# A change to a kernel

A Trainium2 kernel in Tile. Each change is traced through the code before it is run; then its result is given, and at the end why.

## The inputs

From the reference program:

~~~python
D_MODEL = 1024
BATCH = 1
SEQ = 1024
DEPTH = 2
CTX_LEN = 256
GRID_W = 64
N_MIXERS = 3
HEAD_DIM = 64
N_HEADS = D_MODEL // HEAD_DIM
N_KV_HEADS = max(1, N_HEADS // 4)
NA_WIN_H = 8
NA_WIN_W = 16
NA_QCOLS = 16
NA_KCOLS = NA_QCOLS + NA_WIN_W
SWA_RADIUS = 128
Q_BLOCK = 128
ROPE_THETA = 10000.0
D_FF = ((8 * D_MODEL // 3 + 127) // 128) * 128
CONV_W = 3
RMS_EPS = 1e-6
NEG_INF = -1e30
N_LAYERS_NA = (DEPTH + N_MIXERS - 1) // N_MIXERS
N_LAYERS_SWA = (DEPTH + N_MIXERS - 2) // N_MIXERS
N_LAYERS_GA = (DEPTH + N_MIXERS - 3) // N_MIXERS
kernel_name = 'hybrid_na_swa_axial_gqa_convffn_trunk'
_drawn_inputs = setup_inputs
def setup_inputs(seed: int = 0) -> dict:
    key = jax.random.key(seed)
    ks = iter(jax.random.split(key, 32))
    d = D_MODEL
    qkv_na = d + 2 * N_HEADS * HEAD_DIM
    qkv_gqa = d + 2 * N_KV_HEADS * HEAD_DIM
    def nrm(shape, scale):
        return scale * jax.random.normal(next(ks), shape, jnp.float32)
    return {
        'x': nrm((BATCH, SEQ, d), 1.0),
        'c': nrm((BATCH, d), 1.0),
        'ctx': nrm((BATCH, CTX_LEN, d), 1.0),
        'c_ctx': nrm((d,), 1.0),
        'w_mod': nrm((DEPTH, d, 6 * d), 0.5 * d ** -0.5),
        'b_mod': nrm((DEPTH, 6 * d), 0.02),
        'g_attn': 1.0 + nrm((DEPTH, d), 0.02),
        'g_ffn': 1.0 + nrm((DEPTH, d), 0.02),
        'na_w_qkv': nrm((N_LAYERS_NA, d, qkv_na), d ** -0.5),
        'na_g_q': 1.0 + nrm((N_LAYERS_NA, HEAD_DIM), 0.02),
        'na_g_k': 1.0 + nrm((N_LAYERS_NA, HEAD_DIM), 0.02),
        'na_rpb': nrm((N_LAYERS_NA, N_HEADS, 2 * NA_WIN_H - 1, 2 * NA_WIN_W - 1), 0.5),
        'na_w_o': nrm((N_LAYERS_NA, d, d), d ** -0.5),
        'swa_w_qkv': nrm((N_LAYERS_SWA, d, qkv_gqa), d ** -0.5),
        'swa_g_q': 1.0 + nrm((N_LAYERS_SWA, HEAD_DIM), 0.02),
        'swa_g_k': 1.0 + nrm((N_LAYERS_SWA, HEAD_DIM), 0.02),
        'swa_sink': nrm((N_LAYERS_SWA, N_HEADS), 0.5),
        'swa_w_o': nrm((N_LAYERS_SWA, d, d), d ** -0.5),
        'ga_w_qkv': nrm((N_LAYERS_GA, d, qkv_gqa), d ** -0.5),
        'ga_g_q': 1.0 + nrm((N_LAYERS_GA, HEAD_DIM), 0.02),
        'ga_g_k': 1.0 + nrm((N_LAYERS_GA, HEAD_DIM), 0.02),
        'ga_w_o': nrm((N_LAYERS_GA, d, d), d ** -0.5),
        'ffn_w_up': nrm((DEPTH, d, 2 * D_FF), d ** -0.5),
        'ffn_conv_w': nrm((DEPTH, CONV_W, 2 * D_FF), CONV_W ** -0.5),
        'ffn_conv_b': nrm((DEPTH, 2 * D_FF), 0.02),
        'ffn_w_down': nrm((DEPTH, D_FF, d), D_FF ** -0.5),
    }
def setup_inputs(seed=0):
    import zlib
    import numpy as np
    out = dict(_drawn_inputs(seed))
    spreads = {}
    factors = {'g_attn': 8.0,
     'g_ffn': 6.342,
     'na_g_q': 8.0,
     'na_g_k': 8.0,
     'na_rpb': 6.385,
     'swa_g_q': 8.0,
     'swa_g_k': 8.0,
     'swa_sink': 8.0,
     'ffn_conv_b': 6.86}
    for name, (base, spread) in spreads.items():
        noise = np.random.default_rng([zlib.crc32(name.encode()), seed]).standard_normal(out[name].shape)
        drawn = base * np.exp(spread * noise) if base else spread * noise
        out[name] = jnp.asarray(drawn.astype(out[name].dtype))
    for name, factor in factors.items():
        out[name] = (out[name] * factor).astype(out[name].dtype)
    return out
~~~

## The kernel

This version passes the check below. Parts that the changes do not touch are left out, as marked.

~~~python
import math
from contextlib import ExitStack
import numpy as np
import concourse.bass as bass
import concourse.tile as tile
from concourse import mybir
from concourse.masks import make_identity
from concourse._compat import with_exitstack
F32 = mybir.dt.float32
F32R = mybir.dt.float32r
AF = mybir.ActivationFunctionType
ALU = mybir.AluOpType
AX = mybir.AxisListType
P = 128
D = 1024
KT = 8
T = 1024
TC = 256
NTOK = T + TC
NT = NTOK // P
H = 16
HP = 8
DH = 64
FF = 2816
FT = FF // P
NKV = 4
# ... lines 27 to 31 left out
    def __init__(self):
        self.jobs = []
    def add(self, gen, rank=0):
        self.jobs.append((rank, gen))
        self.jobs.sort(key=lambda j: j[0])
    def tick(self, n=1):
        for _ in range(n):
# ... lines 39 to 49 left out
class InOrder:
    on = False
    def __init__(self, tc, eng):
        self.tc, self.eng, self.last = tc, eng, None
    def __getattr__(self, name):
        f = getattr(self.eng, name)
        def call(*a, **k):
            r = f(*a, **k)
            if InOrder.on and self.last is not None:
                self.tc.add_manual_dep(r.ins, self.last, mybir.DependencyInfo(
# ... lines 60 to 67 left out
    def __init__(self, caps):
        self.caps = caps
        self.ops = []
        self.writer, self.readers = {}, {}
        self.turns = {}
        self.held = []
    def op(self, eng, dur, fn, reads=(), writes=(), key=0.0, acq=(), rel=()):
        engs = [(eng, dur)] if isinstance(eng, str) else list(zip(eng, dur))
        i = len(self.ops)
        deps = set()
        for r in reads:
            if r in self.writer:
                deps.add(self.writer[r])
            self.readers.setdefault(r, []).append(i)
        for w in writes:
            if w in self.writer:
                deps.add(self.writer[w])
            deps.update(self.readers.get(w, ()))
            self.writer[w], self.readers[w] = i, []
        deps.discard(i)
        turn = []
        for c in {(tag, tok[0]) for tag, tok, _ in acq}:
            turn.append((c, self.turns.get(c, 0)))
            self.turns[c] = turn[-1][1] + 1
        self.ops.append(dict(engs=engs, fn=fn, key=(key, i), deps=deps, acq=acq, rel=rel, turn=turn, w=list(writes)))
# ... lines 93 to 108 left out
        for tag, tok, uses in self.held:
            live[tag].append([tok, uses, 0.0])
        order = []
# ... lines 112 to 138 left out
        done = 0
# ... lines 140 to 204 left out
def trunk_kernel(ctx, tc, xperm, xseq, cc, wmod, bmod, gnorm, na_wqkv, na_gq, na_gk, na_bias, na_wo,
# ... lines 206 to 208 left out
    act, dve, pool, pe, dma = [InOrder(tc, e) for e in (nc.scalar, nc.vector, nc.gpsimd, nc.tensor, nc.sync)]
    cpool = ctx.enter_context(tc.tile_pool(name="const", bufs=1))
    tiny = ctx.enter_context(tc.tile_pool(name="tiny", bufs=2))
    hpool = ctx.enter_context(tc.tile_pool(name="hpool", bufs=2))
    rpool = ctx.enter_context(tc.tile_pool(name="rpool", bufs=3))
    wring = ctx.enter_context(tc.tile_pool(name="wring", bufs=WBUFS))
# ... lines 215 to 220 stand in the diff
    dve.memset(cpad, 0.0)
    dma.dma_start(cpad[:, :, 0:2], cc)
    idf = cpool.tile([P, P], F32, name="idf")
    make_identity(nc, idf)
# ... lines 225 to 234 left out
    modc = cpool.tile([P, 2, 2, 6, 8], F32, name="modc")
# ... lines 236 to 239 left out
    W = Weave()
    def split(dst_hi, dst_lo, src):
        act.activation(dst_hi, src, AF.Copy)
        dve.tensor_tensor(out=dst_lo, in0=src, in1=dst_hi.bitcast(F32), op=ALU.subtract)
    def mod_finish(l, v, acc, alloc):
# ... lines 245 to 248 left out
        for r in range(2):
            src = tp[:, :256].rearrange("p (s g q) -> p g s q", s=2, g=4)[:, :, :, r]
            dst = modc[:, l, r, v, :].rearrange("p (g s) -> p g s", s=2)
# ... lines 252 to 263 left out
    def mod_job(l, v, kt, alloc, wait):
        raw = rpool.tile([P, 1024], F32, tag="raw", name=f"wm{l}{v}{kt}")
        dma.dma_start(raw, wmod[l, kt * P:(kt + 1) * P, v * D:(v + 1) * D])
        for _ in range(wait):
            yield
        acc = alloc()
# ... lines 270 to 280 left out
    def rsqrt_gen(v, n, tag, res, wait=0):
# ... lines 282 to 285 left out
        for _ in range(1 + wait):
# ... lines 287 to 290 left out
    class Norm:
        def __init__(self, x, n, lw, alloc, alloc2=None):
            self.x, self.n, self.lw, self.alloc, self.alloc2 = x, n, lw, alloc, alloc2 or alloc
            self.acc = None
            self.sq = None
            self.done = 0
        def square(self, kt):
            n = self.n
            if kt > 0:
                if kt == 1:
                    self.acc = self.alloc()
                k = kt - 1
                g = k % 4
                pe.matmul(self.acc[32 * g:32 * g + 32, :n], ones[:, :32], self.sq[:, :n],
                          start=(k < 4), stop=(k >= 4), skip_group_check=True)
            if kt < KT:
                self.sq = self.lw.tile([P, 512], F32, tag="sq", name="sq", bufs=2)
                act.activation(self.sq[:, :n], self.x[:, kt, :], AF.Square)
# ... lines 309 to 332 left out
        def apply(self, l, r, which, hi, lo, t0, n):
            sl = slice(t0, t0 + n)
            pend = None
            for kt in range(KT + 1):
# ... lines 337 to 344 left out
                if pend is not None:
                    k, t = pend
                    dve.scalar_tensor_tensor(out=lo[:, k, sl], in0=t[:, :n], scalar=modc[:, l, r, 3 * which, k:k + 1],
                                             in1=hi[:, k, sl].bitcast(F32), op0=ALU.add, op1=ALU.subtract)
                    self.done = k + 1
                pend = nxt
                yield
    def h_tiles(nm, n):
        t = [[hpool.tile([P, KT, 512], F32R, tag=f"h{s}", name=f"{nm}{c}{s}", bufs=2) for s in ("hi", "lo")]
             for c in range(2)]
        if n == 3:
# ... lines 356 to 361 stand in the diff
    def t_pe(n):
        return max(n, 256) / 2400.0
    def t_dve(n):
        return 0.065 + n / 960.0
    def t_act(n):
        return 0.094 + n / 1200.0
    def t_actp(n):
        return 0.051 + n / 1200.0
    def t_pool(n):
        return 0.15 + n / 480.0
# ... lines 372 to 376 left out
    class Slabs:
        def __init__(self, src, engs):
            self.src, self.engs, self.w, self.raw = src, engs, {}, {}
        def load(self, i):
            raw = rpool.tile([P, 1024], F32, tag="raw", name="slab")
            dma.dma_start(raw[:, :768], self.src[i // 4, i % 4])
            self.raw[i] = raw
        def hi(self, i):
            self.w[i] = [a[:, :768] for a in w_pair()]
            act.activation(self.w[i][0], self.raw[i][:, :768], AF.Copy)
        def lo(self, i, e):
            hi, lo = self.w[i]
            ENG[e].tensor_tensor(out=lo, in0=self.raw[i][:, :768], in1=hi.bitcast(F32), op=ALU.subtract)
        def get(self, i):
            return [a.rearrange("p (k c) -> p k c", k=2) for a in self.w[i]]
        def ahead(self, n):
            self.n_ahead = n
            for i in range(n):
                self.load(i)
            for i in range(n):
                self.hi(i)
                self.lo(i, "pool" if i < 2 else "dve")
# ... lines 399 to 404 left out
    def plan_qkv_mm(sc, key, psa, h, tt, slabs, s, J, c0=0, hkey=None):
        hh, hl = h[tt // 4]
        sl = slice((tt % 4) * P, (tt % 4) * P + P)
        for kt in range(KT):
            def mm(e, kt=kt):
                if kt == 0:
                    J["acc"] = psa("mm", F32)
                wh, wl = [a[:, kt % 2, c0:384] for a in slabs.get(4 * s + kt // 2)]
                for i, (a, w) in enumerate(((hh, wh), (hl, wh), (hh, wl))):
                    pe.matmul(J["acc"][:, c0:384], a[:, kt, sl], w, start=(kt == 0 and i == 0),
                              stop=(kt == KT - 1 and i == 2))
# ... lines 416 to 420 left out
        I = J["id"]
# ... lines 422 to 452 left out
    def plan_su(sc, key, I, units, groups, psa, wk, reads, write, n_add):
        J = {}
        K = lambda *a: I + a
# ... lines 456 to 476 left out
        uses = [sum(1 for g in groups if any(u == k for _, _, us in g for u, _ in us)) for k in range(2)]
# ... lines 478 to 522 left out
        for gi, g in enumerate(groups):
# ... lines 524 to 536 left out
            def hi(e, gi=gi, cols=cols):
                J["hi", gi] = wk.tile([P, 512], F32R, tag="pthi", name="pthi", bufs=PTB)
                act.activation(J["hi", gi][:, :cols], J["pt", gi][:, :cols], AF.Copy)
            sc.op("act", t_actp(cols), hi, reads=[K("pt", gi)], writes=[K("hi", gi)], key=key,
                  acq=[("pthi", K("hi", gi), 2)])
            def lo(e, gi=gi, cols=cols):
                J["lo", gi] = wk.tile([P, 512], F32R, tag="ptlo", name="ptlo", bufs=PTB)
                dve.tensor_tensor(out=J["lo", gi][:, :cols], in0=J["pt", gi][:, :cols],
                                  in1=J["hi", gi][:, :cols].bitcast(F32), op=ALU.subtract)
            sc.op("dve", t_dve(cols), lo, reads=[K("pt", gi), K("hi", gi)], writes=[K("lo", gi)], key=key,
                  acq=[("ptlo", K("lo", gi), 1)], rel=[K("pt", gi), K("hi", gi)])
            for part in ("hi", "lo"):
# ... lines 549 to 555 left out
                sc.op("pe", len(g) * t_pe(256), pvm, reads=[K(part, gi)] + [vk for _, vk, _ in g], writes=[K("pv")], key=key,
                      acq=[("pv", K("pv"), 1)] if first == 0 else (),
                      rel=[K(part, gi)] + ([vk for _, vk, _ in g] if part == "lo" else []))
                first += len(g)
        def up(e):
            J["up"] = wk.tile([DH, 256], F32, tag="pvup", name="pvup", bufs=2)
            act.activation(J["up"], J["pv"][DH:P, :256], AF.Copy)
        sc.op("act", t_actp(256), up, reads=[K("pv")], writes=[K("up")], key=key, acq=[("pvup", K("up"), 1)])
# ... lines 564 to 569 stand in the diff
            tc.tile_pool(name="lw0", bufs=2, reuse_waits="tile") as lw, \
            tc.tile_pool(name="ps0", bufs=1, space=PS) as ps:
        norms = []
        xs = {}
        for c in (2, 0, 1):
            t0, n = CH[c]
# ... lines 576 to 581 left out
        for kt in range(KT):
# ... lines 583 to 587 left out
        def stats(c):
            nm = Norm(xs[c], CH[c][1], lw, lambda: ps.tile([P, 512], F32, tag=f"n{c}", name="nps", bufs=1))
# ... lines 590 to 594 left out
        for c in (2, 0, 1):
            W.add(stats(c))
            W.drain()
        for kt in range(KT):
            for v in range(2):
                mod_mm(accs[v], kt, raws[kt][:, v, :], kt == 0, kt == KT - 1)
        for v in range(2):
            sb = tiny.tile([P, 256], F32, tag="modsb", name="modsb0", bufs=2)
            act.activation(sb, accs[v][:, :256], AF.Copy)
            W.add(mod_finish(0, v, sb, lambda: ps.tile([P, 512], F32, tag="modt", name="modt", bufs=2)))
        W.drain()
        for c, nm in norms:
            W.add(nm.apply(0, int(c == 2), 0, h[c][0], h[c][1], 0, CH[c][1]))
            W.drain()
    fin = ph.enter_context(tc.tile_pool(name="fin0", bufs=1, reuse_waits="tile"))
    wk = ph.enter_context(tc.tile_pool(name="wk0", bufs=2, reuse_waits="tile"))
    ps = ph.enter_context(tc.tile_pool(name="psa0", bufs=1, space=PS, reuse_waits="tile"))
# ... lines 612 to 614 left out
    psa = ps_alloc(ps)
    SBUFS, PTB = 5, 2
# ... lines 617 to 620 left out
    dma.dma_start(gq, na_gq)
    dma.dma_start(gk, na_gk)
    gg = fin.tile([P, DH], F32, name="gg")
    dve.scalar_tensor_tensor(out=gg, in0=gq, scalar=DH ** -0.5, in1=gk, op0=ALU.mult, op1=ALU.mult)
    kkl = fin.tile([P, 2, T], F32R, name="kkl")
    kll = fin.tile([P, T], F32R, name="kll")
    def pair(a):
# ... lines 628 to 633 stand in the diff
    AHEAD, TAILT = 4, 3
    QA = (("dve", "pool"), (0.47, 1.1))
    QB = ("pool", 1.27)
    def plan_na_qkv(n):
        hp, tt = n // NT, ORDER[n % NT]
        key = n + QKEY
        I = ("q0", hp, tt)
        J = dict(id=I)
        K = lambda *a: I + a
        cx = tt >= 8
# ... lines 644 to 646 left out
            J["raw"] = wk.tile([P, 384], F32, tag="qraw", name="qraw", bufs=2)
# ... lines 648 to 661 left out
            ENG[e].tensor_tensor(out=vt[:, :, DH:P], in0=pair(J["raw"][:, 256:384]), in1=vt[:, :, 0:DH].bitcast(F32),
                                 op=ALU.subtract)
# ... lines 664 to 731 left out
    def plan_na_su(n):
        hp, i = divmod(n, 10)
        su, e = (4, 0, 1, 2, 3)[i // 2], i % 2
        key = n + LEAD
        f = F[hp]
        I = ("su0", hp, su, e)
        b = {0: 0, 1: 1, 3: 2}.get(su)
        if b is not None:
            def load(eng):
                b0, b1 = BSEG[b]
                t = wk.tile([P, 640], F32, tag="bias", name="bias", bufs=3)
                dma.dma_start(t[:, :b1 - b0], na_bias[2 * hp + e, :, b0:b1])
                bias[hp, e, b] = t
# ... lines 745 to 747 left out
        reads = [("kkc", hp), ("klc", hp)] + [("q", hp, 2 * su + k) for k in range(2)]
        for k in range(2):
            tt = 2 * su + k
            ch = NA_SEES[tt] if tt < 8 else ()
            def get(tt=tt, ch=ch):
                q = f["q"][tt]
                u = dict(q=q[:, e, :], qh=q[r, e, :], kkc=f["kkc"][:, e, :], klc=f["klc"][r, :], sink=None)
                if tt < 8:
                    ks = slice(ch[0] * P, (ch[-1] + 1) * P)
# ... lines 757 to 767 left out
        if su < 4:
# ... lines 769 to 774 left out
            if k0 + 2 < 8:
                g.append(val(k0 + 2) + ([(1, col(k0 + 1, k0 + 2))],))
            groups.append(g)
        ok = ("osb", hp, su)
        def write(sc, J, K):
            def add(eng):
                if e == 0:
# ... lines 782 to 791 stand in the diff
        key = 9 + 2 * n
        st = {}
        def load(e):
            st["raw"] = rpool.tile([P, 1024], F32, tag="raw", name="wm")
            dma.dma_start(st["raw"], wmod[0, kt * P:(kt + 1) * P, v * D:(v + 1) * D])
        I = ("mod", v, kt)
        sc.op("dma", 1.8, load, writes=[I + ("raw",)], key=key - 4, acq=[("raw", I + ("raw",), 1)])
        def mm(e):
            st["acc"] = psa("pt", F32)
            mod_mm(st["acc"], kt, st["raw"], True, True)
        sc.op("pe", 0.503, mm, reads=[I + ("raw",)], writes=[I + ("acc",)], key=key, acq=[("pt", I + ("acc",), 1)],
              rel=[I + ("raw",)])
        def add(e):
            if kt == 0:
                mod_sum[0, v] = tiny.tile([P, 256], F32, tag="modsb", name="modsb", bufs=2)
                dve.tensor_copy(mod_sum[0, v], st["acc"][:, :256])
            else:
                dve.tensor_tensor(out=mod_sum[0, v], in0=mod_sum[0, v], in1=st["acc"][:, :256], op=ALU.add)
        sc.op("dve", t_dve(256), add, reads=[I + ("acc",)], writes=[("modsum", v)], key=key, rel=[I + ("acc",)])
        if kt == KT - 1:
# ... lines 812 to 818 left out
            sc.op("dve", 0.4, fin_, reads=[("modt", v)], writes=[("modc", v)], key=key, rel=[("modt", v)])
    for hp in range(HP):
        for j in range(4):
            slabs.plan(sc, 4 * hp + j, NT * hp + QKEY, NT)
        for k in range(NT):
            plan_na_qkv(NT * hp + k)
        for k in range(10):
# ... lines 826 to 835 stand in the diff
        lw = ph.enter_context(tc.tile_pool(name=f"lw{l + 1}", bufs=2, reuse_waits="tile"))
        ps = ph.enter_context(tc.tile_pool(name=f"psf{l}", bufs=2, space=PS, reuse_waits="tile"))
        def ps_u(nm):
            return ps.tile([P, 2, 512], F32, tag="u", name=nm, bufs=2)
        def ps_dn():
            return ps.tile([P, 512], F32, tag="dn", name="dn", bufs=2)
        def ps_uc():
            return ps.tile([P, 512], F32, tag="uc", name="uc", bufs=1)
# ... lines 844 to 850 stand in the diff
            if ft < FT:
                pos["a", ft] = len(srcs)
                srcs.append(w_up[l, ft])
            if ft > 0 and ft != FT - 1:
                pos["d", ft - 1] = len(srcs)
                srcs.append(w_down[l, ft - 1])
            if ft < FT:
                pos["g", ft] = len(srcs)
                srcs.append(w_up[l, ft + FT])
# ... lines 860 to 867 stand in the diff
                raw = rpool.tile([P, 1024], F32, tag="raw", name="wraw")
                dma.dma_start(raw, srcs[i])
                wst[i] = raw
                cnt["dma"] += 1
        def w_split(i):
            while cnt["split"] <= min(i, len(srcs) - 1):
                j = cnt["split"]
                w_dma(j + 1)
                a, b = w_pair()
                split(a, b, wst[j])
                wst[j] = (a, b)
# ... lines 879 to 915 stand in the diff
            if h2[c] is None:
                if c < 2:
                    h2[c] = [hpool.tile([P, KT, 512], F32R, tag=f"h{s}", name=f"h2{l}{s}", bufs=2) for s in ("hi", "lo")]
                else:
                    h2[c] = [hpool.tile([P, KT, 256], F32R, tag=f"hc{s}", name=f"h2c{s}", bufs=1) for s in ("hi", "lo")]
            nm.square(KT)
# ... lines 922 to 931 stand in the diff
                m = 0
                for kt in range(KT):
                    ks = slice(kt * P, (kt + 1) * P)
                    for w, o in ((whi, ot[c][0]), (whi, ot[c][1]), (wlo, ot[c][0])):
                        pe.matmul(acc[:, 0, :n], w[:, ks], o[:, kt, :], start=(m == 0), stop=(m == 23))
                        m += 1
                    if kt == 1 and dt > 0:
                        dve.scalar_tensor_tensor(out=X[c][:, dt - 1, :], in0=pacc[:, 0, :n],
                                                 scalar=modc[:, l, int(c == 2), 2, dt - 1:dt], in1=X[c][:, dt - 1, :],
# ... lines 941 to 946 stand in the diff
                        W.tick()
                pacc = acc
                i += 1
            dve.scalar_tensor_tensor(out=X[c][:, KT - 1, :], in0=pacc[:, 0, :n],
                                     scalar=modc[:, l, int(c == 2), 2, KT - 1:KT], in1=X[c][:, KT - 1, :],
                                     op0=ALU.mult, op1=ALU.add)
            nm.square(KT - 1)
# ... lines 954 to 956 left out
        def up_mm(st, part, c, k0):
            whi, wlo = wst[pos["ag"[part], st["ft"]]]
            acc = st["u", part][:, c, :] if c < 2 else st["uc"][:, part * 256:part * 256 + 256]
            for k in (k0, k0 + 1):
                assert nms[c].done > k
                ks = slice(k * P, (k + 1) * P)
# ... lines 963 to 965 left out
        def conv_gen(st, part, which):
            ft = st["ft"]
            w = cv[:, l, ft + part * FT, :]
            if ("U", part) not in st:
                st["U", part] = gp.tile([P, NTOK], F32, tag=f"u{part}", name=f"u{part}", bufs=1)
# ... lines 971 to 976 left out
            for tap, d in ((0, -1), (2, 1)):
                for acc, t0, n in segs:
                    for a in range(0, n, CONV_STEP):
                        lo, hi = max(a, -d), min(a + CONV_STEP, n - max(d, 0))
# ... lines 981 to 1007 left out
        def down_evac(acc, fts, dt, c):
            t0, n = chunks[c]
# ... lines 1010 to 1017 left out
        def down(fts, dt, c):
            t0, n = chunks[c]
            acc = ps_dn()
            ds = slice(dt * P, (dt + 1) * P)
            for ft in fts:
                assert (ft, c) in ready, (l, ft, c, ready)
                whi, wlo = wst[pos["d", ft]]
                hi, lo = G[ft]
# ... lines 1026 to 1030 left out
        def flush():
            while dq:
                down_evac(*dq.pop(0))
        todo = []
        mods = list(mods)
        mi = 0
        nticks = 0
        w_split(pos["g", 0])
# ... lines 1039 to 1045 stand in the diff
                order = [(0, 2), (1, 2), (0, 0), (0, 1), (1, 0), (1, 1)]
            half = len(order) // 2
            for oi, (part, c) in enumerate(order):
                if ("u", part) not in st:
                    st["u", part] = ps_u("u")
                if c == 2 and "uc" not in st:
                    st["uc"] = ps_uc()
                for k0 in range(0, KT, 2):
# ... lines 1054 to 1058 left out
                    if k0 == 2:
                        if oi == 0:
                            w_split(pos["g", ft])
                        elif oi == half:
                            w_split(pos["a", ft + 1] if ft + 1 < FT else pos["d", ft])
                    if k0 == 6 and oi == half - 1 and ft > 0:
                        pass
                    if mods and ft > 0 and nticks % 9 == 0:
                        W.add(mod_job(*mods.pop(0), ps_misc, 8))
                if ft == FT - 1 and c > 0:
                    W.add(conv_gen(st, part, (c - 1,)))
                elif ft < FT - 1 and c == nch - 1:
                    W.add(conv_gen(st, part, range(nch - 1)))
                if oi == half - 1 and ft > 0 and ft < FT - 1:
                    todo += [((ft - 1,), dt, c2) for dt in range(KT) for c2 in range(nch)]
        e, f = FT - 2, FT - 1
        pend = [((e, f), 2), ((e, f), 0), ((e, f), 1)] if nch == 3 else [((e,), 0), ((f,), 0), ((e, f), 1)]
        while todo:
            down(*todo.pop(0))
            W.tick()
        w_split(pos["d", FT - 1])
        if tail:
            tail()
        for fts, c in pend:
            nm = after(X, c, lw, (ps_uc, ps_misc if c == 0 else lambda: ps_u("nps")[:, 0, :]), "norm") if fts[-1] == f and after else None
# ... lines 1084 to 1093 left out
        W.drain()
        return ph, X
    h = sums1 = None
    def after0(X, c, lw, alloc, what):
# ... lines 1098 to 1100 left out
        def gen(nm):
# ... lines 1102 to 1108 left out
                sums1 = rpool.tile([P, 1024], F32, tag="raw", name="sums1")
# ... lines 1110 to 1114 left out
            if c == 0:
                t0 = CH[c][0]
# ... lines 1117 to 1131 left out
    for k in range(2):
        dma.dma_start(rc[:, :, k, :], rope_c)
        dma.dma_start(rs[:, :, k, :], rope_s)
        pool.tensor_tensor(out=rc[:, :, k, :], in0=rc[:, :, k, :],
                           in1=gqk[:, k, :].unsqueeze(1).to_broadcast([P, 8, DH]), op=ALU.mult)
        for a, b in ((0, 32), (32, 0)):
# ... lines 1138 to 1144 stand in the diff
    wk = ph.enter_context(tc.tile_pool(name="wk1", bufs=2, reuse_waits="tile"))
    ps = ph.enter_context(tc.tile_pool(name="psa1", bufs=1, space=PS, reuse_waits="tile"))
    psa = ps_alloc(ps)
    kkl1 = fin.tile([P, T], F32R, name="kkl1")
# ... lines 1149 to 1154 stand in the diff
        K = lambda *a: ("n1",) + a
        key = -100
        for k in range(KT):
            sc.op("x", HREADY / KT, lambda e: None, writes=[("h1", 0, k)], key=key)
        def mp(e):
            B["mp"] = psa("pt", F32)
# ... lines 1161 to 1192 left out
            def load(e, j=j):
                B["x", j] = rpool.tile([P, 1024], F32, tag="raw", name="x1")
                dma.dma_start(B["x", j], x_dram[:, KT * n + 2 * j * n:KT * n + 2 * (j + 1) * n])
# ... lines 1196 to 1212 left out
    def plan_sw_qkv(n):
        g, tt = n // NT, ORDER[n % NT]
        key = n / NT * 16 + QKEY1
        odd = g % 2
        lat = tt < 8
        I = ("q1", g, tt)
        J = dict(id=I)
        K = lambda *a: I + a
# ... lines 1221 to 1224 left out
            J["raw"] = wk.tile([P, 384], F32, tag="qraw", name="qraw", bufs=2)
# ... lines 1226 to 1238 left out
            ENG[e].tensor_tensor(out=vt[:, DH:P], in0=J["raw"][:, 320:384], in1=vt[:, 0:DH].bitcast(F32), op=ALU.subtract)
# ... lines 1240 to 1299 left out
        def kev(e):
            if tt == ORDER[0]:
                f["kkc"] = fin.tile([P, TC], F32R, tag="kkc", name="kkc", bufs=2)
            dst = kkl1[:, tt * P:(tt + 1) * P] if lat else f["kkc"][:, (tt - 8) * P:(tt - 7) * P]
# ... lines 1304 to 1310 left out
        if lat:
            def trq(e):
                J["pt"] = psa("pt", F32R)
                for i in range(4):
                    pe.transpose(J["pt"][:, i * P:(i + 1) * P], J["st"][:, i, :], idr)
            sc.op("pe", 0.22, trq, reads=[K("qh"), K("ql")], writes=[K("pt")], key=key, acq=[("pt", K("pt"), 1)],
                  rel=[K("st")])
            def qev(e):
# ... lines 1319 to 1324 stand in the diff
        key = n + LEAD1
        f = F1[g]
        lo, hi = max(j - 1, 0), min(j + 1, 7)
        ks = slice(lo * P, (hi + 1) * P)
        odd = g % 2
        I = ("su1", g, j, pr)
        units = []
        for k in range(2):
# ... lines 1333 to 1338 left out
            units.append(dict(nl=(hi - lo + 1) * P, sink=1, get=get, mask_key=[], rel_c=[("q", g, j), ("kkc", g)],
                              rel_l=[("q", g, j)]))
        reads = [("q", g, j), ("kkc", g), ("kl", odd, 8)]
        reads += [("kk", t) for t in range(lo, hi + 1)] + [("kl", odd, t) for t in range(lo, hi + 1)]
        lst = [(8, 0), (9, P)] + [(b, TC + (b - lo) * P) for b in range(lo, hi + 1)]
        lst = [(lambda t=t: f["v"][t], ("v", g, t), [(0, c), (1, c)]) for t, c in lst]
        ok = ("osb", g, j // 4, pr)
# ... lines 1346 to 1360 stand in the diff
        sc.hold("w", ("w", i), NT)
    plan_norm1()
    for g in range(NKV):
        for j in range(4):
            if 4 * g + j >= slabs.n_ahead:
                slabs.plan(sc, 4 * g + j, 16 * g + QKEY1 if g else -200, NT)
        for k in range(NT):
# ... lines 1368 to 1377 stand in the diff
    r = np.arange(16)
    for kb in (0, 1, 2, 6, 7):
        qr, qc = np.repeat(r, 8), np.tile(np.arange(8), 16) + kb * 8
        kr = np.concatenate([np.repeat(r, 8) for _ in NA_SEES[kb]])
# ... lines 1382 to 1384 left out
        ok = (kr >= rs[:, None]) & (kr < rs[:, None] + 8) & (kc >= cs[:, None]) & (kc < cs[:, None] + 16)
# ... lines 1386 to 1397 left out
def _lay_x(x, ctx):
    parts = []
    for a in (x[:512], x[512:], ctx):
        parts.append(a.T.reshape(KT, P, -1).transpose(1, 0, 2).reshape(P, -1))
    return np.ascontiguousarray(np.concatenate(parts, axis=1))
# ... lines 1403 to 1405 left out
def layout(i):
    i = {k: np.asarray(v) for k, v in i.items()}
    x, cx = i["x"][0], i["ctx"][0]
# ... lines 1409 to 1448 left out
def build(arrays):
    import concourse.bacc as _bacc
    nc = _bacc.Bacc("TRN2", target_bir_lowering=False, num_devices=1, dynamic_dma_scratch_size=64)
    args = [nc.dram_tensor(f"in_{n}_dram", arrays[n].shape, mybir.dt.from_np(arrays[n].dtype), kind="ExternalInput").ap()
            for n in _INS]
    args.append(nc.dram_tensor("out_0_dram", (P, KT, T), F32, kind="ExternalOutput").ap())
# ... lines 1455 to 1464 left out
~~~

## The check

Each version is built for the chip and then run in the instruction-level simulator with its race detector on. The run must end, and the outputs must be finite and agree with the reference within bounds. A version can fail by a data race, a semaphore race, a deadlock, NaN or inf, wrong values, a read of memory that it has not written, or a refusal by the build. The simulator fills memory that was never written with NaN and refuses most reads of bytes that still belong to an earlier tile. Tile gives a tile its slot at its first write; tiles of one tag take their slots in the order in which the code first writes them, while other ready work may be reordered; a deadlock over slots is found when the kernel is built. The race detector takes semaphore waits and drains, with what follows from them, as order. Queue order serves between TensorE's matmuls and transposes, except in the row-tile case below; on another engine it does not order a compute instruction's write after an earlier compute instruction's read, whatever the distance. It also counts as data races, when nothing orders them, two engines on one PSUM bank and 32-partition quadrant, reads included; two matmuls from different row tiles of one tiling mode into one bank and quadrant; and two Pool instructions in which different Q7 cores both read or both write the same 16 partitions, the cores being counted from each operand's start partition. A wait on an engine's compute instruction covers its earlier compute instructions. Most reads of SBUF or PSUM bytes last written under another tensor's name are refused, padding included.

## Change 1, to the kernel above

~~~diff
--- before.py
+++ after.py
@@ -215,6 +215,7 @@
     dpool = ctx.enter_context(tc.tile_pool(name="dram", bufs=1, space=bass.MemoryType.DRAM))
     o_dram = [dpool.tile([HP, P, NTOK], F32, name="o_dram0"), dpool.tile([HP, P, T], F32, name="o_dram1")]
     x_dram = dpool.tile([P, KT * T], F32, name="x_dram")
+    c_dram = dpool.tile([P, KT * TC], F32, name="c_dram")
     def w_pair():
         return [wring.tile([P, 1024], F32R, tag=t, name=t) for t in ("whi", "wlo")]
     cpad = cpool.tile([P, KT, 32], F32, name="cpad")
@@ -356,6 +357,7 @@
             t.append([hpool.tile([P, KT, 256], F32R, tag=f"hc{s}", name=f"{nm}c{s}", bufs=1) for s in ("hi", "lo")])
         return t
     CH = [(0, 512), (512, 512), (1024, 256)]
+    WG0, WG1 = 5, 5
     CONV_STEP, CONV_YIELD = 1024, True
     ORDER = (8, 9, 0, 1, 2, 3, 4, 5, 6, 7)
     ENG = dict(pe=pe, act=act, dve=dve, pool=pool, dma=dma)
@@ -564,6 +566,64 @@
         write(sc, J, K)
     WL0 = (("dve", "pool"), (0.87, 1.75))
     WL1 = ("pool", 1.75)
+    class Pair:
+        def __init__(self, tiles):
+            self.tiles = tiles
+        def __getitem__(self, i):
+            p, k, t = i
+            return self.tiles[k // 4][p, k % 4, t]
+    class Oproj:
+        def __init__(self, sc, l, c, n, psa, gate, c_gate, w_gate):
+            self.sc, self.l, self.c, self.n, self.psa, self.gate, self.c_gate, self.w_gate = sc, l, c, n, psa, gate, c_gate, w_gate
+            self.ot, self.acc, self.w, self.raw = {}, {}, {}, {}
+        def o_tiles(self, c):
+            if c not in self.ot:
+                if c == 2:
+                    self.ot[2] = [hpool.tile([P, KT, 256], F32R, tag=f"hc{s}", name=f"oc{s}", bufs=1) for s in ("hi", "lo")]
+                else:
+                    for k in range(2):
+                        self.ot[k] = [hpool.tile([P, KT, 512], F32R, tag=f"h{s}", name=f"o{k}{s}", bufs=2)
+                                      for s in ("hi", "lo")]
+            return self.ot[c]
+        def split(self, c, name, n, src, dst, key, reads, rel):
+            sc = self.sc
+            def hi(e):
+                act.activation(dst(self.o_tiles(c)[0]), src(), AF.Copy)
+            def lo(e):
+                ENG[e].tensor_tensor(out=dst(self.ot[c][1]), in0=src(), in1=dst(self.ot[c][0]).bitcast(F32), op=ALU.subtract)
+            g = self.c_gate if c == 2 else self.gate
+            sc.op("act", t_act(n), hi, reads=reads + g, writes=[("oh",) + name], key=key, rel=rel)
+            sc.op(("pool", "dve"), (t_pool(n), t_dve(n)), lo, reads=reads + [("oh",) + name], writes=[("ol",) + name], key=key,
+                  rel=rel)
+        def weights(self, i, src, key, uses):
+            sc = self.sc
+            def load(e):
+                self.raw[i] = rpool.tile([P, 1024], F32, tag="raw", name="woraw")
+                dma.dma_start(self.raw[i], src)
+            def hi(e):
+                self.w[i] = w_pair()
+                act.activation(self.w[i][0], self.raw[i], AF.Copy)
+            def lo(e):
+                ENG[e].tensor_tensor(out=self.w[i][1], in0=self.raw[i], in1=self.w[i][0].bitcast(F32), op=ALU.subtract)
+            r = ("woraw", i)
+            sc.op("dma", 1.8, load, reads=self.w_gate, writes=[r], key=key, acq=[("raw", r, 2)])
+            sc.op("act", t_act(1024), hi, reads=[r], writes=[("woh", i)], key=key, acq=[("w", ("wo", i), uses)], rel=[r])
+            sc.op(("pool", "dve"), (2.28, 1.13), lo, reads=[r, ("woh", i)], writes=[("wol", i)], key=key, rel=[r])
+        def project(self, dt, key, parts, evac):
+            sc, n = self.sc, self.n
+            I = ("oa", dt)
+            for kt in range(KT):
+                def mm(e, kt=kt):
+                    if kt == 0:
+                        self.acc[dt] = self.psa("mm", F32)
+                    ks = slice(kt * P, (kt + 1) * P)
+                    hi, lo = self.ot[self.c]
+                    for i, (w, o) in enumerate(((0, hi), (0, lo), (1, hi))):
+                        pe.matmul(self.acc[dt][:, :n], self.w[dt][w][:, ks], o[:, kt, :], start=(kt == 0 and i == 0),
+                                  stop=(kt == KT - 1 and i == 2))
+                sc.op("pe", 3 * t_pe(n), mm, reads=[("woh", dt), ("wol", dt)] + parts[kt] + self.gate, writes=[I], key=key,
+                      acq=[("mm", I, 1)] if kt == 0 else (), rel=[("wo", dt)])
+            evac(dt, I)
     ph = ExitStack()
     slabs = Slabs(na_wqkv, WL0)
     with tc.tile_pool(name="x0", bufs=1, reuse_waits="tile") as xp, \
@@ -628,6 +688,9 @@
         return a.rearrange("p (e d) -> p e d", d=DH)
     F = {}
     sc = Sched(CAPS)
+    op0 = Oproj(sc, 0, 2, TC, psa, [("q0", HP - 1, tt, "acc") for tt in range(NT)],
+                [("q0", HP - 1, tt, "acc") for tt in (8, 9)], [("q0", HP - 1, WG0, "acc")])
+    OKEY = 1000
     LEAD, QKEY = 6.0, 0.0
     LEAD1, QKEY1 = 7.0, 0.0
     HREADY, NREADY = 10.0, 2.0
@@ -782,10 +845,20 @@
                     f["o", su] = wk.tile([P, 256], F32, tag="osb", name="osb", bufs=2)
                 dve.tensor_tensor(out=f["o", su][e * DH:(e + 1) * DH], in0=J["pv"][0:DH, :256], in1=J["up"], op=ALU.add)
             sc.op("dve", t_dve(256), add, reads=[K("up"), K("pv")], writes=[ok], key=key,
-                  acq=[("osb", ok, 1)] if e == 0 else (), rel=[K("pv"), K("up")])
-            if e == 1:
+                  acq=[("osb", ok, 1 if hp < HP - 1 else 2 if su == 4 else 4)] if e == 0 else (), rel=[K("pv"), K("up")])
+            if e == 0:
+                return
+            if hp < HP - 1:
                 sc.op("dma", 0.6, lambda eng: dma.dma_start(o_dram[0][hp, :, su * 256:(su + 1) * 256], f["o", su]),
-                      reads=[ok], key=key, rel=[ok])
+                      reads=[ok], writes=[("od", hp, su)], key=key, rel=[ok])
+            elif su == 4:
+                op0.split(2, (2, hp), 256, lambda: f["o", su], lambda a: a[:, hp, :], key, [ok], [ok])
+            else:
+                for c in range(2):
+                    op0.split(c, (c, hp, su), 128,
+                              lambda c=c: f["o", su].rearrange("p (k r c) -> p r k c", k=2, r=16)[:, 8 * c:8 * c + 8],
+                              lambda a: a[:, hp, :].rearrange("p (r k c) -> p r k c", r=8, k=8)[:, :, 2 * su:2 * su + 2],
+                              key, [ok], [ok])
         plan_su(sc, key, I, units, groups, psa, wk, reads, write, 1)
     def plan_mod(n):
         v, kt = 2 + n // 8, n % 8
@@ -826,10 +899,51 @@
             plan_na_su(10 * hp + k)
     for n in range(32):
         plan_mod(n)
+    def plan_oproj0():
+        C = {}
+        for j, (a, b) in enumerate(((0, 4), (4, 7))):
+            def load(e, j=j, a=a, b=b):
+                C[j] = rpool.tile([P, 4, TC], F32, tag="raw", name="craw")
+                dma.dma_start(C[j][:, :b - a], o_dram[0][a:b, :, T:].rearrange("k p t -> p k t"))
+            sc.op("dma", 1.8, load, reads=[("od", k, 4) for k in range(a, b)] + op0.gate, writes=[("craw", j)], key=OKEY + j,
+                  acq=[("raw", ("craw", j), 2)])
+            op0.split(2, (2, "j", j), 256 * (b - a), lambda j=j, n=b - a: C[j][:, :n], lambda x, a=a, b=b: x[:, a:b, :],
+                      OKEY + j, [("craw", j)], [("craw", j)])
+        parts = [[(x, 2, "j", int(k > 3)) for x in ("oh", "ol")] for k in range(7)] + [[(x, 2, 7) for x in ("oh", "ol")]]
+        xin = {}
+        def evac(dt, I):
+            def load(e):
+                xin[dt] = wk.tile([P, 384], F32, tag="qraw", name="cx", bufs=2)
+                dma.dma_start(xin[dt][:, :TC], xseq[:, KT * T + dt * TC:KT * T + (dt + 1) * TC])
+            xk = ("cx", dt)
+            sc.op("dma", 0.6, load, reads=[("q0", HP - 1, ORDER[-1], "raw")], writes=[xk], key=OKEY + dt, acq=[("qraw", xk, 1)])
+            def add(e):
+                dve.scalar_tensor_tensor(out=xin[dt][:, :TC], in0=op0.acc[dt][:, :TC], scalar=modc[:, 0, 1, 2, dt:dt + 1],
+                                         in1=xin[dt][:, :TC], op0=ALU.mult, op1=ALU.add)
+            sc.op("dve", t_dve(TC), add, reads=[I, ("modc", 2), xk], writes=[xk], key=OKEY + dt, rel=[I])
+            sc.op("dma", 0.6, lambda e: dma.dma_start(c_dram[:, dt * TC:(dt + 1) * TC], xin[dt][:, :TC]), reads=[xk],
+                  writes=[("cd", dt)], key=OKEY + dt, rel=[xk])
+        for dt in range(KT + 1):
+            op0.weights(dt, na_wo[dt % KT], OKEY + dt, KT)
+            if dt < KT:
+                op0.project(dt, OKEY + dt, parts, evac)
+        R = {}
+        for kt in range(HP - 1):
+            def load(e, kt=kt):
+                R[kt] = rpool.tile([P, T], F32, tag="raw", name="oraw")
+                dma.dma_start(R[kt], o_dram[0][kt, :, :T])
+            r = ("oraw", kt)
+            sc.op("dma", 1.8, load, reads=[("od", kt, su) for su in range(4)] + op0.gate, writes=[r], key=OKEY + 0.5 + kt,
+                  acq=[("raw", r, 4)])
+            for c in range(2):
+                op0.split(c, (c, kt), 512, lambda c=c, kt=kt: R[kt].rearrange("p (k r c) -> p r k c", k=8, r=16)[:, 8 * c:8 * c + 8],
+                          lambda a, kt=kt: a[:, kt, :].rearrange("p (r k c) -> p r k c", r=8, k=8), OKEY + 0.5 + kt, [r], [r])
+    plan_oproj0()
     print('L0 model', sc.run())
     ph.close()
-    def proj_ffn(l, chunks, last, mods, after, tail=None):
+    def proj_ffn(l, chunks, last, mods, after, tail, opj, done_x):
         nch = len(chunks)
+        ot, done = opj.ot, opj.c
         ph = ExitStack()
         gp = ph.enter_context(tc.tile_pool(name=f"gp{l}", bufs=2, reuse_waits="tile"))
         xpool = ph.enter_context(tc.tile_pool(name=f"xf{l}", bufs=1, reuse_waits="tile"))
@@ -844,7 +958,7 @@
         def ps_misc():
             return ps.tile([P, 512], F32, tag="misc", name="misc", bufs=1)
         wo = (na_wo, sw_wo)[l]
-        srcs = [wo[dt] for _ in range(nch) for dt in range(KT)]
+        srcs = [wo[dt] for _ in range(nch - 1) for dt in range(KT)]
         n_wo = len(srcs)
         pos = {}
         for ft in range(FT + 1):
@@ -860,8 +974,8 @@
             if ft == FT - 1:
                 pos["d", ft - 1] = len(srcs)
                 srcs.append(w_down[l, ft - 1])
-        wst = {}
-        cnt = dict(dma=0, split=0)
+        wst = {0: opj.w[KT]}
+        cnt = dict(dma=1, split=1)
         def w_dma(upto):
             while cnt["dma"] < min(upto, len(srcs)):
                 i = cnt["dma"]
@@ -879,37 +993,22 @@
                 cnt["split"] += 1
             w_dma(i + 3)
         X = []
+        w_dma(2)
         for c, (t0, n) in enumerate(chunks):
+            if c in done_x:
+                X.append(done_x[c])
+                continue
             x = xpool.tile([P, KT, n], F32, name=f"x{l}_{c}")
             X.append(x)
-        ot = h_tiles(f"o{l}", nch)
-        def x_load(c):
+        todo_x = [(c, k) for c in range(min(nch, 2)) if c not in done_x for k in range(0, KT, 2)]
+        def x_load(c, k):
             t0, n = chunks[c]
-            dma.dma_start(X[c], (xseq, x_dram)[l][:, KT * t0:KT * (t0 + n)].rearrange("p (k t) -> p k t", k=KT))
-        def o_load(kt):
-            raw = rpool.tile([P, T], F32, tag="raw", name="oraw")
-            dma.dma_start(raw, o_dram[l][kt, :, :T])
-            for c in range(2):
-                hi, lo = ot[c][0][:, kt, :], ot[c][1][:, kt, :]
-                if l == 0:
-                    src = raw.rearrange("p (k r c) -> p r k c", k=8, r=16)[:, 8 * c:8 * c + 8]
-                    hi, lo = [a.rearrange("p (r k c) -> p r k c", r=8, k=8) for a in (hi, lo)]
-                else:
-                    src = raw[:, 512 * c:512 * (c + 1)]
-                split(hi, lo, src)
-        w_dma(1)
-        for kt in range(KT):
-            o_load(kt)
-            if kt == 1:
-                x_load(0)
-                w_split(0)
-        x_load(1)
-        if nch == 3:
-            x_load(2)
-            for k in range(0, KT, 4):
-                raw = rpool.tile([P, 4, TC], F32, tag="raw", name="oraw")
-                dma.dma_start(raw, o_dram[l][k:k + 4, :, T:].rearrange("k p t -> p k t"))
-                split(ot[2][0][:, k:k + 4, :], ot[2][1][:, k:k + 4, :], raw)
+            src = c_dram if c == 2 else (xseq, x_dram)[l][:, KT * t0:KT * (t0 + n)]
+            dma.dma_start(X[c][:, k:k + 2, :], src[:, k * n:(k + 2) * n].rearrange("p (k t) -> p k t", k=2))
+        x_load(*todo_x.pop(0))
+        for k in range(0, KT, 2):
+            if nch == 3:
+                x_load(2, k)
         h2 = [None] * 3
         nms = {}
         def finish_norm(nm, c):
@@ -922,10 +1021,22 @@
             yield
             yield from nm.rstd()
             yield from nm.apply(l, int(c == 2), 1, h2[c][0], h2[c][1], 0, chunks[c][1])
+        def norm_done(c):
+            nm = nms[c]
+            for k in range(0, KT, 2):
+                nm.square(k)
+                nm.square(k + 1)
+                yield
+            yield from finish_norm(nm, c)
+        for c in range(nch):
+            nms[c] = Norm(X[c], chunks[c][1], lw, ps_uc, ps_misc)
+        W.add(norm_done(done))
         i = 0
         for c in range(nch):
+            if c == done:
+                continue
             n = chunks[c][1]
-            nm = nms[c] = Norm(X[c], n, lw, ps_uc, ps_misc)
+            nm = nms[c]
             for dt in range(KT):
                 whi, wlo = wst[i]
                 acc = ps_u("oacc")
@@ -941,6 +1052,8 @@
                                                  op0=ALU.mult, op1=ALU.add)
                     if kt == 2:
                         w_split(i + 1)
+                        if todo_x:
+                            x_load(*todo_x.pop(0))
                     if kt == 4 and dt > 0:
                         nm.square(dt - 1)
                     if kt % 2:
@@ -1039,7 +1152,7 @@
         for ft in range(FT):
             st = dict(ft=ft)
             if ft == 0:
-                order = [(p, c) for c in range(nch) for p in range(2)]
+                order = [(p, c) for c in ((0, 2, 1) if nch == 3 else (0, 1)) for p in range(2)]
             else:
                 order = [(p, c) for p in range(2) for c in range(nch)]
             if ft == FT - 1 and nch == 3:
@@ -1138,7 +1251,7 @@
             pool.tensor_tensor(out=rs[:, :, k, a:a + 32], in0=rs[:, :, k, a:a + 32],
                                in1=gqk[:, k, b:b + 32].unsqueeze(1).to_broadcast([P, 8, 32]), op=ALU.mult)
     slabs = Slabs(sw_wqkv, WL1)
-    ph, X = proj_ffn(0, CH, False, [(1, v, kt) for v in range(6) for kt in range(KT)], after0, lambda: slabs.ahead(AHEAD))
+    ph, X = proj_ffn(0, CH, False, [(1, v, kt) for v in range(6) for kt in range(KT)], after0, lambda: slabs.ahead(AHEAD), op0, {})
     ph.close()
     ph = ExitStack()
     fin = ph.enter_context(tc.tile_pool(name="fin1", bufs=1, reuse_waits="tile"))
@@ -1149,6 +1262,8 @@
     kl2 = fin.tile([P, NTOK], F32R, name="kl2")
     F1 = {}
     sc = Sched(CAPS)
+    op1 = Oproj(sc, 1, 0, 512, psa, [("q1", NKV - 1, tt, "acc") for tt in range(NT)], [],
+                [("q1", NKV - 1, WG1, "acc")])
     def plan_norm1():
         B = dict()
         nt, n = 4, 512
@@ -1319,6 +1434,7 @@
                 q = f["q"][tt] = fin.tile([P, 4, P], F32R, tag="q", name="q", bufs=8)
                 copy(e, q.rearrange("p a b -> p (a b)"), J["pt"].bitcast(F32))
             sc.op("act", t_actp(512), qev, reads=[K("pt")], writes=[qk], key=key, acq=[("q", qk, 8)], rel=[K("pt")])
+    O = {}
     def plan_sw_su(n):
         g, i = divmod(n, 16)
         j, pr = i // 2, i % 2
@@ -1346,15 +1462,20 @@
         def write(sc, J, K):
             def add(e):
                 if j % 4 == 0:
-                    f["o", pr] = wk.tile([P, 512], F32, tag="osb", name="osb", bufs=2)
+                    f["o", pr] = O[j // 4, pr] = wk.tile([P, 512], F32, tag="osb", name="osb", bufs=2)
                 for k in range(2):
                     dve.tensor_tensor(out=f["o", pr][k * DH:(k + 1) * DH, (j % 4) * P:(j % 4 + 1) * P],
                                       in0=J["pv"][0:DH, k * P:(k + 1) * P], in1=J["up"][:, k * P:(k + 1) * P], op=ALU.add)
             sc.op("dve", 2 * t_dve(128), add, reads=[K("up"), K("pv")], writes=[ok], key=key,
-                  acq=[("osb", ok, 1)] if j % 4 == 0 else (), rel=[K("pv"), K("up")])
-            if j % 4 == 3:
-                sc.op("dma", 0.6, lambda e: dma.dma_start(o_dram[1][2 * g + pr, :, (j - 3) * P:(j + 1) * P], f["o", pr]),
-                      reads=[ok], key=key, rel=[ok])
+                  acq=[("osb", ok, 1 if g < NKV - 1 else 2)] if j % 4 == 0 else (), rel=[K("pv"), K("up")])
+            if j % 4 < 3:
+                return
+            kt = 2 * g + pr
+            if g < NKV - 1:
+                sc.op("dma", 0.6, lambda e: dma.dma_start(o_dram[1][kt, :, (j - 3) * P:(j + 1) * P], f["o", pr]),
+                      reads=[ok], writes=[("od", kt, j // 4)], key=key, rel=[ok])
+            else:
+                op1.split(j // 4, (j // 4, kt), 512, lambda: O[j // 4, pr], lambda a: a[:, kt, :], key, [ok], [ok])
         plan_su(sc, key, I, units, [lst[i:i + 2] for i in range(0, len(lst), 2)], psa, wk, reads, write, 2)
     sc.hold("raw", "sums1", 1)
     for i in range(slabs.n_ahead):
@@ -1368,10 +1489,41 @@
             plan_sw_qkv(NT * g + k)
         for k in range(16):
             plan_sw_su(16 * g + k)
+    def plan_oproj1():
+        xt = [None, None]
+        for k in range(2):
+            def load(e, k=k):
+                xt[k] = hpool.tile([P, 4, 512], F32, tag=("hchi", "hclo")[k], name=f"x1_{k}", bufs=1)
+                dma.dma_start(xt[k].rearrange("p k t -> p (k t)"), x_dram[:, 2048 * k:2048 * (k + 1)])
+            sc.op("dma", 3.2, load, reads=op1.gate, writes=[("xc", k)], key=OKEY + k)
+        def evac(dt, I):
+            def add(e):
+                x = xt[dt // 4][:, dt % 4, :]
+                dve.scalar_tensor_tensor(out=x, in0=op1.acc[dt], scalar=modc[:, 1, 0, 2, dt:dt + 1], in1=x,
+                                         op0=ALU.mult, op1=ALU.add)
+            sc.op("dve", t_dve(512), add, reads=[I, ("xc", dt // 4)], writes=[("x", dt)], key=OKEY + dt, rel=[I])
+        R = {}
+        for kt in range(6):
+            def load(e, kt=kt):
+                R[kt] = rpool.tile([P, T], F32, tag="raw", name="oraw")
+                dma.dma_start(R[kt], o_dram[1][kt])
+            r = ("oraw", kt)
+            sc.op("dma", 1.8, load, reads=[("od", kt, k) for k in range(2)] + op1.gate, writes=[r], key=OKEY - 6 + kt,
+                  acq=[("raw", r, 4)])
+            for c in range(2):
+                op1.split(c, (c, kt), 512, lambda c=c, kt=kt: R[kt][:, 512 * c:512 * (c + 1)], lambda a, kt=kt: a[:, kt, :],
+                          OKEY - 6 + kt + 100 * c, [r], [r])
+        parts = [[(x, 0, kt) for x in ("oh", "ol")] for kt in range(KT)]
+        for dt in range(KT + 1):
+            op1.weights(dt, sw_wo[dt % KT], OKEY + dt, KT)
+            if dt < KT:
+                op1.project(dt, OKEY + dt, parts, evac)
+        return xt
+    xt1 = plan_oproj1()
     print("L1 model", sc.run())
     ph.close()
     c1.close()
-    ph, X = proj_ffn(1, CH[:2], True, [], None)
+    ph, X = proj_ffn(1, CH[:2], True, [], None, None, op1, {0: Pair(xt1)})
     ph.close()
 def _na_bias_index():
     tabs = []
~~~

### Trace

**1. Hunks in order.**
- `c_dram`: DRAM tile [128, 2048].
- `WG0, WG1 = 5, 5`: gate indices.
- `Pair`, `Oproj`: new classes. They use hpool tags `hhi/hlo/hchi/hclo`, rpool `raw`, wring `whi/wlo` and PSUM tag `mm`.
- `op0`: created with gates on `("q0", 7, tt, "acc")`.
- Layer 0 `write`: `osb` use counts 1/2/4, key `("od", hp, su)`, and splits straight into the o tiles for hp = 7.
- `plan_oproj0`: context projection, x in a `qraw` tile, result to `c_dram`.
- `proj_ffn`: one fewer chunk of wo, `wst[0]` preset, x loads in pieces, a job `norm_done`, the done chunk skipped.
- ft = 0 `order`: chunks 0, 2, 1 when `nch == 3`.
- Layer 1: `op1`, dictionary `O`, `plan_oproj1` with x tiles in tags `hchi/hclo`, `Pair(xt1)` passed on.

**2. Layer 0 direct splits.** Do the shapes agree? For hp = 7, su = 0, the source `"p (k r c) -> p r k c", k=2, r=16` on 256 columns has c = 8. The slice `8*c:8*c+8` gives [128, 8, 2, 8]. The destination is 512 = 8·8·8, sliced `2*su:2*su+2`, also [128, 8, 2, 8]. For su = 3 the slice is 6:8, the last. The removed loader had k = 8, of which su covers two, so the mapping is the same. Uses: two chunks, each with hi and lo, give 4; su = 4 has one split, 2. Both match the `acq` counts.

**3. Tag slots of the o tiles.** Could an o tile be first written while h is still read? `hhi` has two slots, held by h[0] and h[1]. Each split reads `self.gate`, the acc keys of all ten token tiles of hp 7, which were planned before its su operations. Context splits use tt 8 and 9, the only readers of h[2] in `plan_qkv_mm` through `h[tt // 4]`. The gates put those matmuls earlier in emission, so the slots come free.

**4. Context projection.** For dt = 0, kt = 0..7 each issue three matmuls with N = 256; start is on the first and stop on the last. `rel=[("wo", dt)]` occurs eight times against `uses` = KT = 8. `parts[k]` names "j",0 for k 0..3, "j",1 for 4..6 and (2,7) for 7, covering `x[:, 0:4]`, `x[:, 4:7]` and hp 7. `craw` 1 is written for `:b - a` = 3 rows, and `C[j][:, :n]` reads 3. Evacuation is a VectorE operation with one PSUM and one SBUF tensor, which is legal. `modc[:, 0, 1, 2, dt]` is the former index for c == 2, and `("modc", 2)` is planned by `plan_mod` earlier.

**5. c_dram.** Who writes before `x_load(2, k)`? dt writes columns `dt*256:(dt+1)*256`. The load takes `k*256:(k+2)*256` for k = 0, 2, 4, 6, so all 2048 columns are written first, by tracked DMAs of one DRAM tile.

**6. Weight ring.** `weights(8)` splits `na_wo[0]`; `wst = {0: opj.w[KT]}` hands that pair to i = 0. `cnt` starts at 1/1; `w_dma(2)` loads i = 1, and at kt == 2 `w_split(1)` splits it. For layer 0 i runs 0..15 over 2·8 sources. For layer 1 it runs 0..7. The indices agree.

**7. norm_done against PSUM tag `uc` (one slot).** Does chunk 0's accumulator come while chunk 2's is unfinished? There are four ticks per dt, at odd kt. Ticks 1..4 issue squares 0..7, and tick 5 issues `square(KT)`. Chunk 0's `square(1)`, which allocates, is at dt = 2, kt = 4, after tick 10. So all of chunk 2's statistic matmuls are issued by then. Its accumulator is read in `rstd`, whose lines are left out; no cycle is visible.

**8. Layer 1.** x tiles [128, 4, 512] fp32 are 8192 bytes per partition, like [128, 8, 256]. `x_dram[:, 2048*k:...]` is four kt of 512. `Pair[:, 5, :]` gives `tiles[1][:, 1, :]`. `O[j // 4, pr]` is overwritten by each g, but lambdas of g = 3 use it after the g = 3 add through `[ok]`. The uses of `osb` there are 2. These hold.

**9. The new order at ft = 0, nch = 3.** It is (0,0), (1,0), (0,2), (1,2), (0,1), (1,1). What depends on chunk 2 being last? The unchanged line is:
`elif ft < FT - 1 and c == nch - 1: W.add(conv_gen(st, part, range(nch - 1)))`.
It fires at (0,2) and (1,2), with `which` = 0 and 1. In the last ft, `c > 0` adds `(c - 1,)`: 0 after chunk 1, 1 after chunk 2. So `which` = 0 is the sequence of chunks 0 and 1 in `st["u", part]`, which is 1024 columns in two banks. For ft = 0 the convolution of part 0 is therefore queued before `up_mm(st, 0, 1, ...)` has written `st["u", 0][:, 1, :]`.

**10. Can the queue delay it enough?** Ahead of it stands at most `finish_norm` of chunk 1: one step, the R steps of `rstd`, and nine of `apply`. The tick lines in the ft loop are left out; take r ticks per k0. Layer 1 uses the same code with two chunks. There (0,1) is the third group, and `assert nms[c].done > k` for k = 7 at its k0 = 6 demands about 10 + R ≤ 11r. In layer 0 the convolution of part 0 is added after 12r ticks and chunk 1 of part 0 starts after 16r. By that bound the norm is already finished, leaving about 4r ticks in group (1,2) for the convolution to start. Only an unseen waiting loop could loosen this.

**11. What the read finds.** `conv_gen` takes its PSUM segments in chunks of up to `CONV_STEP` = 1024, so its emitted instruction reads bank 1 of the `u` tile before any instruction writes it. Tile orders by emission, so no dependency on the later matmul exists. Earlier tiles of this tag, `oacc`, wrote only `acc[:, 0, :n]`; bank 1 still holds bytes of an earlier pool's tile, or nothing. The simulator refuses such a read, before a wrong value can be compared. ft ≥ 1 keeps chunk 2 last and is sound.

**12. Weighing.** The o splits, the context projection, the weight hand-over and layer 1 hold on the printed lines. The `uc` slot is a lesser doubt. The fault expected first is the layer 0, ft = 0 convolution reading chunk 1's part of `u` ahead of its matmuls. The forecast is a refused read of memory not written under that tile. The remaining uncertainty is in the unseen tick lines.

Verdict before the run: it reads memory that it has not written, or goes out of bounds (chance of passing: 14 in 100).

### Result

The version read memory that it had not written, or went out of bounds.

~~~text
RuntimeError: Attempt to read data for psum tensor u_11789 (id: 777) accessed memory that's potentially conflicting with
  - mm_10061 (line 674, id: 689)
  - mm_10991 (line 674, id: 753)
~~~

## Trying a fix

Steps 9 and 11 found it: `u_11789` is a `u` tile of layer 0's `ft` = 0, read before its chunk 1 matmuls. The bytes still belong to `mm_10061` and `mm_10991`, likely accumulators of the preceding PSUM pool in that bank, one left beyond the columns of the other. The new `order` fires `c == nch - 1` one chunk early.

~~~diff
--- before.py
+++ after.py
@@ -1181,5 +1181,5 @@
                 if ft == FT - 1 and c > 0:
                     W.add(conv_gen(st, part, (c - 1,)))
-                elif ft < FT - 1 and c == nch - 1:
+                elif ft < FT - 1 and c == order[-1][1]:
                     W.add(conv_gen(st, part, range(nch - 1)))
                 if oi == half - 1 and ft > 0 and ft < FT - 1:
~~~

With three chunks at `ft` = 0, `order[-1][1]` is 1, so each part's convolution is queued after its last group, fifth and sixth as before the change. Elsewhere it equals `nch - 1`. The order 0, 2, 1 stays. The risks are the single `uc` slot, taken at the third group while chunk 1's statistics may still be pending in left-out tick lines, and a later fault that the refused read hid, in layer 1 above all. Passing is likelier than not. Chance of passing: 77 in 100.

The patched version passed the check.

The run confirms that the patched version passes the check, which covers the `uc` slot in the build and layer 1 in the simulator; it was not run on a chip. The patch cures the fault: each part's convolution is queued after both latent chunks, and the order 0, 2, 1 stays. "Elsewhere it equals `nch - 1`" is false in layer 0's last `ft`, where `order[-1][1]` is 1; `ft < FT - 1` keeps that case out. The printed lines show no other place to mend.

## Why change 1 failed

The rule is the checker's: most reads of bytes last written under another tensor's name are refused. Tile takes a read's producers from the writes emitted before it, so the queued convolution cannot wait for matmuls that come later in the code.

In the original kernel chunk 2 came last in every `ft < FT - 1` with three chunks, so `c == nch - 1` meant that the part was complete.

A chip would be harmed: the convolution would take stale PSUM data, since the later matmuls cannot be its producers (not run).

The trace in hindsight. Step 9 decided it, by running the new order against the unchanged trigger, and step 11 named the refusal. Step 10 rests on left-out tick and `rstd` lines and is only a bound; the result settles that the read did come too early. The last sentence of step 11 is too wide: in layer 0's last `ft` the order puts chunk 2 first, and that case is sound because the `c > 0` branch queues `(c - 1,)` there. As to the `uc` doubt of step 7, the patched version keeps those lines and passed.

To carry over. When a loop's order list is changed, check every condition that uses one index value to mean "last", here `c == nch - 1`, and confirm that all parts which the triggered job reads have been emitted by then.
